# A change to a kernel

A Trainium2 kernel in raw Bass. Each change is traced through the code before it is run; then its result is given, and at the end why.

## The inputs

From the reference program:

~~~python
D_MODEL = 2048
BATCH = 1
SEQ = 256
DEPTH = 1
DEC_BATCH = 8
DEC_SEQ = 1
PAST_LEN = 2048
PAGE_SIZE = 128
HEAD_DIM = 64
N_HEADS_A = 16
N_KV_A = 2
G_A = N_HEADS_A // N_KV_A
N_HEADS_B = 16
D_A = N_HEADS_A * HEAD_DIM
D_B = N_HEADS_B * HEAD_DIM
D_MIX = D_A + D_B
D_IN = D_A + 2 * N_KV_A * HEAD_DIM + 3 * D_B
WINDOW_A = 128
DILATIONS = ((128, 1), (512, 4), (2048, 16))
WINDOW_B_MAX = 2048
ROT_DIM = HEAD_DIM // 4
ROPE_THETA = 500000.0
D_FF = 5632
CONV_W = 3
BLOCK = 128
EPS = 1e-6
NEG = -1e30
kernel_name = 'hymba_swa_sink_dilated_convffn_step'
_drawn_inputs = setup_inputs
def setup_inputs(seed: int = 0) -> dict:
    key = jax.random.key(seed)
    ks = jax.random.split(key, 24)
    def nrm(k, shape, scale):
        return jax.random.normal(k, shape, jnp.float32) * scale
    na = min(WINDOW_A, PAST_LEN)
    nbf = min(WINDOW_B_MAX, PAST_LEN)
    return {
        'x_prompt': nrm(ks[0], (BATCH, SEQ, D_MODEL), 1.0),
        'x_sample': nrm(ks[1], (DEC_BATCH, DEC_SEQ, D_MODEL), 1.0),
        'cache_a_k': nrm(ks[2], (DEPTH, DEC_BATCH, na, N_KV_A, HEAD_DIM), 1.0),
        'cache_a_v': nrm(ks[3], (DEPTH, DEC_BATCH, na, N_KV_A, HEAD_DIM), 1.0),
        'cache_b_k': nrm(ks[4], (DEPTH, DEC_BATCH, nbf, N_HEADS_B, HEAD_DIM), 1.0),
        'cache_b_v': nrm(ks[5], (DEPTH, DEC_BATCH, nbf, N_HEADS_B, HEAD_DIM), 1.0),
        'state_conv': nrm(ks[6], (DEPTH, DEC_BATCH, CONV_W - 1, D_FF), 1.0),
        'w_in': nrm(ks[7], (DEPTH, D_MODEL, D_IN), D_MODEL ** -0.5),
        'w_out': nrm(ks[8], (DEPTH, D_MIX, D_MODEL), D_MIX ** -0.5),
        'attn_sinks': nrm(ks[9], (DEPTH, N_KV_A, G_A), 0.5),
        'g_out_a': 1.0 + nrm(ks[10], (DEPTH, D_A), 0.05),
        'g_out_b': 1.0 + nrm(ks[11], (DEPTH, D_B), 0.05),
        'g_pre_mix': 1.0 + nrm(ks[12], (DEPTH, D_MODEL), 0.05),
        'g_post_mix': 1.0 + nrm(ks[13], (DEPTH, D_MODEL), 0.05),
        'g_pre_ffn': 1.0 + nrm(ks[14], (DEPTH, D_MODEL), 0.05),
        'g_post_ffn': 1.0 + nrm(ks[15], (DEPTH, D_MODEL), 0.05),
        'w_gate': nrm(ks[16], (DEPTH, D_MODEL, D_FF), D_MODEL ** -0.5),
        'w_up': nrm(ks[17], (DEPTH, D_MODEL, D_FF), D_MODEL ** -0.5),
        'conv_w': nrm(ks[18], (DEPTH, CONV_W, D_FF), CONV_W ** -0.5),
        'conv_b': nrm(ks[19], (DEPTH, D_FF), 0.02),
        'w_down': nrm(ks[20], (DEPTH, D_FF, D_MODEL), D_FF ** -0.5),
    }
def setup_inputs(seed=0):
    import zlib
    import numpy as np
    out = dict(_drawn_inputs(seed))
    spreads = {}
    factors = {'attn_sinks': 4.401, 'conv_b': 4.979}
    for name, (base, spread) in spreads.items():
        noise = np.random.default_rng([zlib.crc32(name.encode()), seed]).standard_normal(out[name].shape)
        drawn = base * np.exp(spread * noise) if base else spread * noise
        out[name] = __import__('jax').numpy.asarray(drawn.astype(out[name].dtype))
    for name, factor in factors.items():
        out[name] = (out[name] * factor).astype(out[name].dtype)
    return out
~~~

## The kernel

This version passes the check below. Parts that the changes do not touch are left out, as marked.

~~~python
from contextlib import ExitStack
import numpy as np
import concourse.bass as bass
from concourse import mybir
F32 = mybir.dt.float32
F32R = mybir.dt.float32r
ALU = mybir.AluOpType
ACT = mybir.ActivationFunctionType
AX = mybir.AxisListType
P = 128
D_MODEL, D_FF = 2048, 5632
HD, H_A, KV_A, H_B = 64, 16, 2, 16
SEQ, NDEC, PAST = 256, 8, 2048
TOK = SEQ + NDEC
# ... lines 15 to 18 left out
NEG = 1e30
MT = D_MODEL // P
OT = 8
FT = D_FF // P
CH = 1024
RING = 4
G_IN = 17
G_OUT = D_MODEL // 256
G_FF = D_FF // 256
N_IN, N_OUTA, N_OUTB, N_GU, N_DOWN = G_IN * 4, G_OUT * 2, G_OUT * 2, G_FF * 8, 2 * FT
# ... lines 29 to 35 stand in the diff
B_OUTB = STEPS
B_GU = B_OUTB + N_OUTB
B_DOWN = B_GU + N_GU
KEYS_B = 320
KB = KEYS_B + 1
KA = WINDOW_A + 1
KSPLIT_B = ((0, 128), (128, 256), (256, KB))
KSPLIT_A = ((0, 65), (65, KA))
C_GPM, C_GQM, C_GPF, C_GQF = 0, 16, 32, 48
C_GOUT = 64
C_CW = 80
# ... lines 47 to 51 left out
T_MA, T_MB, T_COS, T_SIN, T_MD = 0, 384, 768, 768 + TOK, 768 + 2 * TOK
N_TAB = T_MD + KB
# ... lines 54 to 59 left out
GROUPS = groups_in()
GI = {(kind, t): gi for gi, (kind, t, _) in enumerate(GROUPS)}
def q_group(T):
    return GI[("qB", T)] if T < 4 else GI[("qA", T - 4)]
def group_end(gi):
    return 4 * (gi + 1) if gi < G_IN else N_IN + 2 * (gi - G_IN + 1)
# ... lines 66 to 82 stand in the diff
    "aload": [63],
    "A": [57, 58, 59, 60, 61, 62, 63, 64, 65, 66, 67, 68, 69, 70, 71, 72],
    "aS": [70],
    "aT": [71],
    "aR": [74],
# ... lines 88 to 92 left out
def make_plan():
    plan = {n: [] for n in range(-1, N_ATT + 1)}
    add = lambda n, *s: plan[n].append(s)
    for gi in range(G_IN):
        add(4 * gi + 4, "evac", gi)
    for g in range(G_OUT):
        add(N_IN + 2 * g + 2, "evac", G_IN + g)
    add(2, "ss")
# ... lines 101 to 108 stand in the diff
            add(s0 + STEP["T"][t], "T", t, a)
# ... lines 110 to 122 stand in the diff
        add(STEP["W0"][j], "W", 0, j)
    add(STEP["ND0"][0], "ND", 0)
    add(53, "vtr", 4)
    add(54, "vdec")
# ... lines 127 to 142 left out
    return plan
PLAN = make_plan()
ORDER = {}
for _n in sorted(PLAN):
# ... lines 147 to 153 stand in the diff
    return MISC.index((kind,) + args)
class Line:
    def __init__(self, eng, sem):
        self.eng, self.sem, self.n, self.at = eng, sem, 0, 0
    def do(self, ins):
        ins.then_inc(self.sem, 1)
        self.n += 1
        return self.n
    def need(self, n):
        self.eng.wait_ge(self.sem, self.at + n)
    def step(self, ins):
        self.need(self.do(ins))
    def loop(self, i, per):
        self.at, self.start, self.per = i * per, self.n, per
    def end(self, trips):
        assert self.n - self.start == self.per
        self.at = 0
# ... lines 171 to 177 stand in the diff
            return ctx.enter_context(nc.semaphore(name))
        def sb(name, shape, dt=F32, into=ctx):
            return into.enter_context(nc.sbuf_tensor(name, shape, dt))
        xT = sb("xT", [P, MT, TOK])
# ... lines 182 to 185 left out
        ident = sb("ident", [P, P])
        ones = sb("ones", [P, P])
        eps = sb("eps", [P, 1])
        rB = sb("rB", [P, TOK])
# ... lines 190 to 196 left out
        with ExitStack() as att:
            def sa(name, shape, dt=F32):
                return sb(name, shape, dt, att)
            tab = sa("tab", [P, N_TAB])
            oBh = sa("oBh", [P, OT, TOK], F32R)
            oBl = sa("oBl", [P, OT, TOK], F32R)
            qs = sa("qs", [P, 2, 2, TOK])
            ks = sa("ks", [P, 2, 2, TOK])
# ... lines 205 to 212 stand in the diff
            vnA = sa("vnA", [P, 2, P])
            onat = sa("onat", [P, 2, OT * P])
            Sm = sa("Sm", [P, 2, 384])
            PT = sa("PT", [P, 2, 384])
            r1 = sa("r1", [P, 2, TOK])
            sh = sa("sh", [P, 2, TOK])
            junk = sh[:, :, 0:256]
# ... lines 220 to 228 stand in the diff
                KtA = sb("KtA", [P, NDEC, KA], F32, a2)
                VtA = sb("VtA", [65, 2, NDEC, P], F32, a2)
                aSc = sb("aSc", [65, 256], F32, a2)
# ... lines 232 to 241 stand in the diff
            gl = sb("gl", [P, FT, TOK], F32R, ffn)
            U = sb("U", [P, 2, NU], F32, ffn)
            cv = sb("cv", [P, 2, NU - 2], F32, ffn)
            ge = sb("ge", [P, 2, TOK], F32, ffn)
# ... lines 246 to 249 left out
        U_dec = U[:, :, SEQ + 2:NU].rearrange("p k (s c) -> p k s c", c=3)
        def per_head(c):
            return small[:, c:c + 16].rearrange("p (t b a) -> p t b a", t=2, b=2)
        mn, ll, es, rl = (per_head(c) for c in (0, 16, 32, 48))
# ... lines 254 to 260 stand in the diff
        x_landed = [sem(f"x_landed{c}") for c in range(4)]
        gains_landed, par_landed = sem("gains_landed"), sem("par_landed")
        tab_landed = sem("tab_landed")
# ... lines 264 to 271 left out
        evac_done = sem("evac_done")
        misc_ready = sem("misc_ready")
        misc_free = sem("misc_free")
# ... lines 275 to 280 left out
        o_taken = sem("o_taken")
        sinkarg_ready = sem("sinkarg_ready")
        sinkexp_ready = sem("sinkexp_ready")
# ... lines 284 to 294 stand in the diff
        od_sq = sem("od_sq")
# ... lines 296 to 302 stand in the diff
        x1_ready, h2h_ready, h2l_ready = sem("x1_ready"), sem("h2h_ready"), sem("h2l_ready")
        sum_ready = sem("sum_ready")
        rB_ready = sem("rB_ready")
# ... lines 306 to 322 left out
        def _(sp):
            def load(c, src):
                n, slot, _ = c
# ... lines 326 to 366 stand in the diff
            for c in range(1, 4):
                sp.dma_start(xT[:, 4 * c:4 * c + 4], d["x"][:, 4 * c:4 * c + 4]).then_inc(x_landed[c], 16)
                load(chunk(0, 0, 4, c), d["w_in"][GROUPS[0][2], c])
            sp.dma_start(par[:, C_CW:], d["par"][:, C_CW:]).then_inc(par_landed, 16)
            sp.dma_start(ident[:], d["ident"]).then_inc(tab_landed, 16)
# ... lines 372 to 379 stand in the diff
            with sp.Fori(0, G_FF) as i:
                for j in range(4):
                    load(chunk(B_GU, i, 8, j), d["w_gate"][i * 4 + j])
# ... lines 383 to 387 left out
            for jj in (0, 1, 5, 2, 3, 6, 4, 7):
                sp.wait_ge(out_ready[jj], 1)
                sp.dma_start(d["out_y"][:, 2 * jj:2 * jj + 2], yT[:, 2 * jj:2 * jj + 2]).then_inc(stored, 16)
            sp.wait_ge(stored, 16 * (MT // 2))
        @block.scalar
        def _(act):
            line = Line(act, act_line)
            def split(c):
# ... lines 396 to 399 left out
                nc.scalar.copy(wh[:, slot], raw[:, slot]).then_inc(hi_ready, 1)
            def free_misc(ins):
                ins.then_inc(misc_free, 1)
            def stage(kind, *a):
                if kind == "ss":
                    act.wait_ge(misc_ready, misc(kind, *a) + 1)
                    act.wait_ge(const_ready, 1)
                    free_misc(nc.scalar.activation(rms[:], ps[:, B_M, 0:TOK], ACT.Sqrt, bias=eps[:], scale=1.0 / D_MODEL))
                elif kind == "vtr":
                    T, = a
                    act.wait_ge(misc_ready, misc(kind, *a) + 1)
                    if 2 <= T < 4:
                        act.wait_ge(pv_ready, number("V", T - 2, 3))
                    if T == 4:
                        nc.scalar.copy(vnA[:], ps[:, B_M, 0:256].rearrange("p (b c) -> p b c", b=2)).then_inc(misc_free, 1)
                    else:
                        nc.scalar.copy(vn[:, T % 2], ps[:, B_M].rearrange("p (b c) -> p b c", b=2)).then_inc(misc_free, 1)
# ... lines 417 to 431 stand in the diff
                    p = n % 2
                    act.wait_ge(masked_ready, n)
                    line.do(nc.scalar.activation(Sm[:, p, 0:P], Sm[:, p, 0:P], ACT.Exp, scale=-1.0,
                                                 bias=mn[:, T % 2, 0, h:h + 1], accum_out=ll[:, T % 2, 0, h:h + 1]))
                    nc.scalar.activation(Sm[:, p, P:384], Sm[:, p, P:384], ACT.Exp, scale=-1.0,
                                         bias=mn[:, T % 2, 1, h:h + 1],
                                         accum_out=ll[:, T % 2, 1, h:h + 1]).then_inc(exp_ready, 1)
                elif kind == "T":
# ... lines 440 to 443 left out
                    nc.scalar.copy(PT[:, n % 2], ps[:, B_T, 0:384]).then_inc(pt_copied, 1)
# ... lines 445 to 448 left out
                elif kind == "aS":
                    act.wait_ge(misc_ready, misc(kind, *a) + 1)
                    line.do(nc.scalar.copy(aSc[0:65, 0:128], ps[0:65, B_M, 0:128]))
                    nc.scalar.copy(aSc[0:64, 128:256], ps[0:64, B_M, 128:256]).then_inc(misc_free, 1)
                elif kind == "aT":
                    act.wait_ge(a_min, 1)
                    nc.scalar.activation(aP[:], ps[:, B_M, 0:KA], ACT.Exp, scale=-1.0, bias=amn,
                                         accum_out=al).then_inc(misc_free, 1)
                    nc.scalar.activation(aes, aes, ACT.Exp).then_inc(a_exp, 1)
                elif kind == "aR":
# ... lines 459 to 480 stand in the diff
                    for b in range(2):
                        for c in range(2):
                            k = line.do(nc.scalar.activation(
# ... lines 484 to 489 left out
                    nc.scalar.activation(rm2, ss2, ACT.Sqrt, bias=eps[:], scale=1.0 / (OT * P)).then_inc(norm_a, 1)
                elif kind == "W":
                    X, j = a
                    act.wait_ge(misc_ready, misc(kind, *a) + 1)
                    dst = oBh[:, j, 0:SEQ] if X == 0 else hh[:, j, 0:SEQ]
                    nc.scalar.activation(dst, ps[:, B_M, 0:SEQ], ACT.Copy,
                                         scale=par[:, C_GOUT + 8 * X + j:C_GOUT + 8 * X + j + 1]).then_inc(oh_ready, 1)
                elif kind == "ND":
                    X, = a
                    act.wait_ge(od_sum, X + 1)
                    nc.scalar.activation(rd[:, 1], rd[:, 0], ACT.Sqrt, bias=eps[:], scale=1.0 / (OT * P)).then_inc(norm_a, 1)
                    act.wait_ge(od_gained, X + 1)
                    dst = oBh[:, :, SEQ:TOK] if X == 0 else hh[:, 0:OT, SEQ:TOK]
                    nc.scalar.copy(dst, od[:, 3]).then_inc(oh_ready, 1)
# ... lines 504 to 506 left out
            for j in range(MT):
                if j % 4 == 0:
                    act.wait_ge(x_landed[j // 4], 16)
                nc.scalar.activation(hh[:, j], xT[:, j], ACT.Copy,
                                     scale=par[:, C_GPM + j:C_GPM + j + 1]).then_inc(xh_ready, 1)
# ... lines 512 to 540 left out
            for jj in range(MT // 2):
                act.wait_ge(x1_ready, jj + 1)
                for j in (2 * jj, 2 * jj + 1):
                    nc.scalar.activation(hh[:, j], xT[:, j], ACT.Copy,
                                         scale=par[:, C_GPF + j:C_GPF + j + 1]).then_inc(h2h_ready, 1)
            def ffn_gate(i, first):
# ... lines 547 to 554 left out
                if first:
                    act.wait_ge(sum_ready, 2)
                    nc.scalar.activation(rms[:], ps[:, B_M, 0:TOK], ACT.Sqrt, bias=eps[:],
                                         scale=1.0 / D_MODEL).then_inc(norm_a, 1)
                act.wait_ge(u_ready, i + 1)
                for k in range(2):
                    nc.scalar.activation(cv[:, k], U[:, k, 0:NU - 2], ACT.Identity,
                                         scale=par[:, bass.ds(i * 2 + (C_CW + k), 1)],
# ... lines 563 to 592 left out
            nc.scalar.activation(rms[:], ps[:, 4, 0:TOK], ACT.Sqrt, bias=eps[:], scale=1.0 / D_MODEL).then_inc(norm_a, 1)
        @block.vector
        def _(dve):
# ... lines 596 to 601 left out
            def wide(x, n=2):
                return x.unsqueeze(1).to_broadcast([x.shape[0], n, x.shape[1]])
# ... lines 604 to 609 left out
            def evac(gi):
                dve.wait_ge(weights_used, group_end(gi))
                b = 2 * (gi % 2)
                src = ps[:, b:b + 2, 0:TOK]
                if gi >= G_IN:
                    g = gi - G_IN
                    V.tensor_copy(yT[:, 2 * g:2 * g + 2], src).then_inc(evac_done, 1)
                    return
                kind, t, _ = GROUPS[gi]
# ... lines 619 to 625 stand in the diff
                    line.do(V.tensor_copy(kdup[0:64, 1], kA[64:128]))
                    V.tensor_copy(kdup[64:128, 1], kA[64:128]).then_inc(evac_done, 1)
# ... lines 628 to 634 stand in the diff
                    line.step(rotate(qs[:, t % 2], src, 2, -SCALE))
                    kv = t // 2
                    for half in range(2):
# ... lines 638 to 641 left out
                        if half == 0:
                            line.do(ins)
                        else:
                            ins.then_inc(evac_done, 1)
# ... lines 646 to 660 stand in the diff
                elif kind == "ss":
                    dve.wait_ge(misc_free, misc(kind, *a) + 1)
                    dve.wait_ge(misc_ready, misc(kind, *a) + 1)
                    dve.wait_ge(tab_landed, 32)
                    dve.wait_ge(par_landed, 16)
                    line.do(V.tensor_scalar(sinkn, par[:, C_SINK:C_SINK + H_A + 1], -1.0, None, ALU.mult))
                    line.step(V.reciprocal(rB[:], rms[:]))
# ... lines 668 to 674 stand in the diff
                    p = n % 2
                    dve.wait_ge(scores_ready, n)
                    if n > 2:
# ... lines 678 to 685 left out
                    V.tensor_tensor_reduce(
                        out=Sm[:, p, P:384], in0=ps[:, B_S, P:384], in1=tab[:, m + P:m + 384], scale=1.0, scalar=init,
                        op0=ALU.add, op1=ALU.min, accum_out=mn[:, T % 2, 1, h:h + 1]).then_inc(masked_ready, 1)
                elif kind == "L":
# ... lines 690 to 692 left out
                    V.tensor_tensor(es[:, T % 2], mn[:, T % 2], wide(sk), ALU.add).then_inc(sinkarg_ready, 1)
                elif kind == "O":
# ... lines 695 to 697 left out
                    if T >= 4:
                        dve.wait_ge(misc_ready, misc("W", 0, 2 * (T - 4) + 1) + 1)
# ... lines 700 to 704 left out
                    for b in range(2):
                        ins = V.tensor_tensor(
# ... lines 707 to 713 left out
                elif kind == "aT":
                    dve.wait_ge(misc_ready, misc(kind, *a) + 1)
# ... lines 716 to 721 left out
                    V.tensor_scalar(aP[:], aP[:], ari, None, ALU.mult).then_inc(a_p, 1)
                elif kind == "aV":
                    dve.wait_ge(misc_ready, misc(kind, *a) + 1)
                    o = ps[:, B_M, 0:P].rearrange("p (s h) -> p s h", h=H_A)
                    for kv in range(2):
                        for half in range(2):
# ... lines 728 to 730 left out
                            if (kv, half) == (1, 1):
                                ins.then_inc(misc_free, 1)
                            else:
# ... lines 734 to 751 stand in the diff
                    V.tensor_scalar(bP[:], bP[:], bri, None, ALU.mult).then_inc(b_p, 1)
                elif kind == "N":
                    X, = a
                    dve.wait_ge(norm_a, 2 * X + 1)
# ... lines 756 to 762 left out
                elif kind == "W":
                    X, j = a
                    dve.wait_ge(oh_ready, number_oh(kind, *a))
                    hi = oBh[:, j, 0:SEQ] if X == 0 else hh[:, j, 0:SEQ]
                    lo = oBl[:, j, 0:SEQ] if X == 0 else hh[:, OT + j, 0:SEQ]
                    V.scalar_tensor_tensor(lo, ps[:, B_M, 0:SEQ], par[:, C_GOUT + 8 * X + j:C_GOUT + 8 * X + j + 1],
                                           hi.bitcast(F32), ALU.mult, ALU.subtract).then_inc(misc_free, 1)
# ... lines 770 to 776 stand in the diff
                    dve.wait_ge(misc_ready, misc(kind, *a) + 1)
                    V.tensor_reduce(rd[:, 0], ps[:, B_M, 0:OT * NDEC].rearrange("p (j s) -> p s j", s=NDEC),
                                    AX.X, ALU.add).then_inc(od_sum, 1)
                    dve.wait_ge(norm_a, 2 * X + 2)
# ... lines 781 to 783 left out
                    V.tensor_tensor(od[:, 3], od[:, 2], g, ALU.mult).then_inc(od_gained, 1)
                    dve.wait_ge(oh_ready, number_oh(kind, *a))
                    dve.wait_ge(od_gained, X + 1)
                    hi = oBh[:, :, SEQ:TOK] if X == 0 else hh[:, 0:OT, SEQ:TOK]
                    lo = oBl[:, :, SEQ:TOK] if X == 0 else hh[:, OT:2 * OT, SEQ:TOK]
                    V.tensor_tensor(lo, od[:, 3], hi.bitcast(F32), ALU.subtract).then_inc(misc_free, 1)
# ... lines 790 to 792 left out
            for j in range(MT):
                dve.wait_ge(xh_ready, j + 1)
                V.scalar_tensor_tensor(hl[:, j], xT[:, j], par[:, C_GPM + j:C_GPM + j + 1],
                                       hh[:, j].bitcast(F32), ALU.mult, ALU.subtract).then_inc(xl_ready, 1)
# ... lines 797 to 831 left out
            def ffn(i, first):
# ... lines 833 to 846 left out
                for tap in (1, 2):
                    for k in range(2):
                        ins = V.scalar_tensor_tensor(
# ... lines 850 to 873 left out
            for half in range(2):
# ... lines 875 to 880 left out
                for m in range(8):
                    dve.wait_ge(ysq2_ready, 8 * half + m + 1)
                    j = 8 * half + m
                    V.tensor_scalar(yT[:, j], ps[:, (m + 4) % 8, 0:TOK], par[:, C_GQF + j:C_GQF + j + 1], None,
                                    ALU.mult).then_inc(down_v, 1)
            dve.wait_ge(norm_a, 7)
            V.reciprocal(rB[:], rms[:]).then_inc(rB_ready, 1)
# ... lines 888 to 894 left out
        def _(pool):
            line = Line(pool, pool_line)
            G = nc.gpsimd
            def stage(kind, *a):
                if kind == "evac":
                    gi, = a
                    if gi >= G_IN:
                        return
                    what, t, _ = GROUPS[gi]
                    if what == "kvA":
                        pool.wait_ge(evac_done, gi + 1)
                        G.dma_start(d["out_ka"], kA[:]).then_inc(other_stored, 16)
                        G.dma_start(d["out_va"], vT[:, 0]).then_inc(v_stored, 16)
                    elif what == "kB":
                        pool.wait_ge(evac_done, gi + 1)
                        G.dma_start(d["out_kb"][t], ks[:, t % 2]).then_inc(kv_stored[t % 2], 16)
# ... lines 911 to 932 stand in the diff
                    G.tensor_copy(KtA[:, :, 64], kA[:, SEQ:TOK]).then_inc(aq_ready, 1)
# ... lines 934 to 939 stand in the diff
                                ALU.mult).then_inc(xsq_ready, 1)
            for n in range(N_ATT + 1):
                for s in PLAN[n]:
                    stage(*s)
            def clear_squares():
                G.memset(sqa[:], 0.0).then_inc(ysq_used, 1)
            def add_squares(c, k):
                pool.wait_ge(ysq_ready, k + (8 * c + 1))
                pool.wait_ge(ysq_used, k + (SUMS * c + 1))
                src = sq2 if c == 1 and k % 2 else sq[:]
                G.tensor_tensor(sqa[:], sqa[:], src, ALU.add).then_inc(ysq_used, 1)
            pool.wait_ge(misc_free, len(MISC))
# ... lines 952 to 958 left out
            for jj in range(OWN, MT // 2):
                y2 = yT[:, 2 * jj:2 * jj + 2]
                G.tensor_tensor(y2, y2, rB[:].unsqueeze(1).to_broadcast([P, 2, TOK]), ALU.mult).then_inc(yr_ready, 1)
# ... lines 962 to 1000 left out
        def _(pe):
# ... lines 1002 to 1018 left out
            def take_misc(kind, *a):
                n = misc(kind, *a)
                if n:
                    pe.wait_ge(misc_free, n)
            def stage(kind, *a):
                if kind == "ss":
                    pe.wait_ge(const_ready, 2)
                    for j in range(MT):
                        if j % 4 == 0:
# ... lines 1028 to 1042 stand in the diff
                    pe.wait_ge(evac_done, GI[("vB", T) if T < 4 else ("kvA", 0)] + 1)
                    take_misc(kind, *a)
                    w = 2 if T < 4 else 1
                    for b in range(2):
# ... lines 1047 to 1049 left out
                    ins.then_inc(misc_ready, 1)
                elif kind == "vdec":
                    take_misc(kind, *a)
                    nc.tensor.transpose(ps[0:NDEC, B_M, 0:P], vT[:, 0, SEQ:TOK], ident[:]).then_inc(misc_ready, 1)
                elif kind == "S":
                    T, h = a
                    n = number(kind, *a)
                    pe.wait_ge(evac_done, (GI[("kB", T)] if T < 4 else q_group(T)) + 1)
# ... lines 1058 to 1091 left out
                elif kind == "aS":
# ... lines 1093 to 1099 left out
                    ins.then_inc(misc_ready, 1)
                elif kind == "aT":
# ... lines 1102 to 1105 left out
                    ins.then_inc(misc_ready, 1)
                elif kind == "aR":
# ... lines 1108 to 1111 left out
                    ins.then_inc(misc_ready, 1)
                elif kind == "aV":
                    pe.wait_ge(VtA_full, 16)
                    take_misc(kind, *a)
                    for s in range(NDEC):
                        for c, (k0, k1) in enumerate(KSPLIT_A):
                            ins = nc.tensor.matmul(ps[:, B_M, H_A * s:H_A * s + H_A], VtA[0:k1 - k0, c, s],
# ... lines 1119 to 1130 stand in the diff
                    pe.wait_ge(onat_scaled, X + 1)
                    take_misc(kind, *a)
                    for b in range(2):
                        ins = nc.tensor.transpose(ps[:, B_M, P * b:P * b + P], onat[:, b, P * j:P * j + P], ident[:])
                    ins.then_inc(misc_ready, 1)
                elif kind == "ND":
                    X, = a
                    pe.wait_ge(od_sq, X + 1)
                    take_misc(kind, *a)
                    nc.tensor.matmul(ps[:, B_M, 0:OT * NDEC], ones[:], od[:, 1].rearrange("p j s -> p (j s)"),
                                     start=True, stop=True).then_inc(misc_ready, 1)
# ... lines 1142 to 1149 left out
            for n in range(N_ATT):
                if n < N_IN:
                    gi, c = n // 4, n % 4
                    if c == 0 and gi >= 2:
                        pe.wait_ge(evac_done, gi - 1)
# ... lines 1155 to 1227 left out
def shape_tables():
    tab = np.zeros((P, N_TAB), np.float32)
# ... lines 1230 to 1254 left out
    return np.array(sorted(dist, reverse=True))
def kernel(**inputs):
# ... lines 1257 to 1259 left out
    asc = np.ascontiguousarray
# ... lines 1261 to 1263 left out
    arrays = {
# ... lines 1265 to 1270 left out
    arrays["par"] = asc(np.concatenate([
# ... lines 1272 to 1274 left out
        st.reshape(P, FT * 2 * NDEC), np.broadcast_to(sinks, (P, H_A)), np.tile(sinks, NDEC)[:, None],
    ], axis=1))
# ... lines 1277 to 1280 left out
    for n in ("w_gate", "w_up"):
        w = v[n][0].reshape(4, 4, P, G_FF, 256)
        arrays[n] = asc(w.transpose(3, 0, 2, 1, 4)).reshape(4 * G_FF, P, CH)
    w = v["w_down"][0].reshape(FT, P, 2, CH)
    arrays["w_down"] = asc(w.transpose(2, 0, 1, 3)).reshape(2 * FT, P, CH)
    k = v["cache_a_k"][0].reshape(NDEC, WINDOW_A, P).transpose(2, 0, 1)
# ... lines 1287 to 1296 stand in the diff
    }
# ... lines 1298 to 1305 stand in the diff
    kb, vb = (r[n].transpose(3, 0, 2, 1).reshape(TOK, H_B, HD) for n in ("out_kb", "out_vb"))
    cv = r["out_conv"].transpose(1, 0, 2).reshape(D_FF, 2 + 2 * NDEC)
    last = SEQ - WINDOW_A
# ... lines 1309 to 1317 left out
~~~

## The check

Each version is built for the chip and then run in the instruction-level simulator with its race detector on. The run must end, and the outputs must be finite and agree with the reference within bounds. A version can fail by a data race, a semaphore race, a deadlock, NaN or inf, wrong values, a read of memory that it has not written, or a refusal by the build. The simulator fills memory that was never written with NaN and refuses most reads of bytes that still belong to an earlier tile. The race detector takes semaphore waits and drains, with what follows from them, as order. Queue order serves between TensorE's matmuls and transposes, except in the row-tile case below; on another engine it does not order a compute instruction's write after an earlier compute instruction's read, whatever the distance. It also counts as data races, when nothing orders them, two engines on one PSUM bank and 32-partition quadrant, reads included; two matmuls from different row tiles of one tiling mode into one bank and quadrant; and two Pool instructions in which different Q7 cores both read or both write the same 16 partitions, the cores being counted from each operand's start partition. A wait on an engine's compute instruction covers its earlier compute instructions. Most reads of SBUF or PSUM bytes last written under another tensor's name are refused, padding included.

## Change 1, to the kernel above

~~~diff
--- before.py
+++ after.py
@@ -29,7 +29,6 @@
 CHUNKS = N_IN + N_OUTA + N_OUTB + N_GU + N_DOWN
 SUMS = MT // 2
 OWN = 2
-AHEAD = 6
 OUT_V = 5
 STEPS = N_IN + N_OUTA
 N_ATT = STEPS
@@ -66,17 +65,13 @@
 STEP = {
     "T": [1, 1, 1, 1, 1, 1, 1, 1],
     "V": [2, 2, 2, 2, 2, 2, 2, 2],
-    "qI": [-3, 2],
-    "mul": [-2, 4],
-    "bS": [2, 6],
-    "bT": [3, 11],
-    "pO": [3, 11],
-    "pI": [3, 12],
-    "bM": [7, 15],
-    "bV": [8, 16],
+    "qsel": [-3, -3],
+    "vdx": [1],
+    "bS": [-2, 3],
+    "bR": [0, 5],
+    "bV": [3, 8],
     "gap": [3, 3, 3, 2],
     "s": [1, 2, 2, 1],
-    "qk": [-3],
     "N0": [59],
     "W0": [60, 61, 62, 62, 64, 65, 66, 67],
     "ND0": [67],
@@ -101,8 +96,8 @@
     for t in range(4):
         e = 12 * t + 12
         gap = STEP["gap"][t]
-        add(e + STEP["qk"][0], "qk", t)
         add(e + 1, "vtr", t)
+        add(e + STEP["vdx"][0], "vdx", t)
         for a in range(4):
             s0 = e + STEP["s"][t] + gap * a
             add(s0, "S", t, a)
@@ -110,13 +105,9 @@
             add(s0 + STEP["V"][t], "V", t, a)
         add(s0 + STEP["V"][t], "O", t)
         for v in range(2):
-            add(e + STEP["qI"][v], "qI", 2 * t + v)
-            add(e + STEP["mul"][v], "mul", 2 * t + v)
+            add(e + STEP["qsel"][v], "qsel", 2 * t + v)
             add(e + STEP["bS"][v], "bS", 2 * t + v)
-            add(e + STEP["bT"][v], "bT", 2 * t + v)
-            add(e + STEP["pO"][v], "pO", 2 * t + v)
-            add(e + STEP["pI"][v], "pI", 2 * t + v)
-            add(e + STEP["bM"][v], "bM", 2 * t + v)
+            add(e + STEP["bR"][v], "bR", 2 * t + v)
             add(e + STEP["bV"][v], "bV", 2 * t + v)
     add(STEP["N0"][0], "N", 0)
     for j in range(OT):
@@ -147,7 +138,7 @@
     for _s in PLAN[_n]:
         ORDER.setdefault(_s[0], []).append(_s[1:])
 MISC = [s for n in sorted(PLAN) for s in PLAN[n]
-        if s[0] in ("ss", "qk", "vtr", "vdec", "aS", "aT", "aR", "aV", "W", "ND", "bT")]
+        if s[0] in ("ss", "vtr", "vdx", "vdec", "aS", "aT", "aR", "aV", "W", "ND", "bS", "bR", "bV")]
 def number(kind, *args):
     return ORDER[kind].index(args) + 1
 def misc(kind, *args):
@@ -171,7 +162,7 @@
         self.n = self.start + trips * self.per
 def number_oh(kind, *args):
     return [s for n in sorted(PLAN) for s in PLAN[n] if s[0] in ("W", "ND")].index((kind,) + args) + 1
-def build(nc, d, q_dram, p_dram):
+def build(nc, d):
     ctx = ExitStack()
     with ctx:
         def sem(name):
@@ -205,8 +196,9 @@
             vT = sa("vT", [P, 2, TOK])
             vn = sa("vn", [P, 2, 2, 256])
             vdec = sa("vdec", [NDEC, P])
-            qk = sa("qk", [NDEC, 512])
-            vself = sa("vself", [P, 4, 2, NDEC])
+            v8 = sa("v8", [NDEC, 256])
+            Qsel = sa("Qsel", [P, 2, 260])
+            pT = sa("pT", [P, 384])
             qA = sa("qA", [P, NDEC, H_A])
             kA = sa("kA", [P, TOK])
             kdup = sa("kdup", [P, KV_A, TOK])
@@ -220,9 +212,8 @@
             small = sa("small", [P, 128])
             od = sa("od", [P, 4, OT, NDEC])
             rd = sa("rd", [P, 3, NDEC])
-            bSc = sa("bSc", [P, 48])
-            bSm = sa("bSm", [16, KB])
-            bP = sa("bP", [16, KB])
+            bSm = sa("bSm", [P, KB])
+            bP = sa("bP", [P, KB])
             with ExitStack() as a2:
                 xsq = sb("xsq", [P, MT, TOK], F32, a2)
             with ExitStack() as a2:
@@ -232,10 +223,8 @@
                 aP = sb("aP", [P, KA], F32, a2)
                 aPT = sb("aPT", [65, 256], F32, a2)
             with ExitStack() as a2:
-                Kd = sb("Kd", [P, 3, NDEC, P], F32, a2)
-                qb = sb("qb", [P, NDEC, P], F32, a2)
-                Vd = sb("Vd", [P, NDEC, KB], F32, a2)
-                Pb = sb("Pb", [P, NDEC, KB], F32, a2)
+                Kt = sb("Kt", [P, 2, NDEC, KB], F32, a2)
+                Vk = sb("Vk", [P, 3, NDEC, P], F32, a2)
         NU = SEQ + 2 + 3 * NDEC
         with ExitStack() as ffn:
             gh = sb("gh", [P, FT, TOK], F32R, ffn)
@@ -254,7 +243,7 @@
         ss4 = small[:, 64:68].rearrange("p (b c) -> p b c", b=2)
         ss2, rm2, ri2 = small[:, 68:70], small[:, 70:72], small[:, 72:74]
         amn, al, aes, ari = (small[:, c:c + 1] for c in (74, 75, 76, 77))
-        bmn, bl, bri = (small[0:16, c:c + 1] for c in (78, 79, 80))
+        bmn, bl, bri = (small[:, c:c + 1] for c in (78, 79, 80))
         sinkn = small[:, 82:82 + H_A + 1]
         ps = ctx.enter_context(nc.psum_tensor("ps", [P, 8, 512], F32))
         B_S, B_T, B_O, B_M = 4, 5, 6, 7
@@ -284,11 +273,9 @@
         kv_stored = [sem(f"kv_stored{c}") for c in range(2)]
         v_stored = sem("v_stored")
         KtA_landed, VtA_landed, VtA_full = sem("KtA_landed"), sem("VtA_landed"), sem("VtA_full")
-        Kd_landed, Kd_full, Vd_landed = sem("Kd_landed"), sem("Kd_full"), sem("Vd_landed")
-        q_out, qb_landed, p_out, Pb_landed = sem("q_out"), sem("qb_landed"), sem("p_out"), sem("Pb_landed")
-        kq_ready = sem("kq_ready")
-        bS_ready, bV_ready = sem("bS_ready"), sem("bV_ready")
-        vp_ready = sem("vp_ready")
+        Kt_landed = [sem(f"Kt_landed{c}") for c in range(2)]
+        Vk_landed, Vk_full = sem("Vk_landed"), sem("Vk_full")
+        qsel_ready = sem("qsel_ready")
         norm_a = sem("norm_a")
         onat_scaled = sem("onat_scaled")
         oh_ready = sem("oh_ready")
@@ -296,7 +283,6 @@
         od_sum = sem("od_sum")
         od_gained = sem("od_gained")
         aq_ready = sem("aq_ready")
-        zero_ready = sem("zero_ready")
         a_min, a_exp, a_p = sem("a_min"), sem("a_exp"), sem("a_p")
         b_exp, b_p = sem("b_exp"), sem("b_p")
         ysq_ready, ysq_used = sem("ysq_ready"), sem("ysq_used")
@@ -326,41 +312,6 @@
                 if not isinstance(n, int) or n >= RING:
                     sp.wait_ge(lo_ready, n - (RING - 1))
                 sp.dma_start(raw[:, slot], src).then_inc(raw_landed[slot], 16)
-            def stage(kind, *a):
-                if kind == "ss":
-                    sp.wait_ge(misc_ready, misc("ss") + 1)
-                    sp.wait_ge(zero_ready, 1)
-                    load_K(0)
-                    load_V(0)
-                elif kind == "bS" and a[0] + 1 < OT:
-                    load_K(a[0] + 1)
-                elif kind == "bM" and a[0] + 1 < OT:
-                    load_V(a[0] + 1)
-                elif kind == "qI":
-                    u, = a
-                    t, v = u // 2, u % 2
-                    sp.wait_ge(misc_free, misc("qk", t) + 1)
-                    sp.dma_start(Kd[64:65, 2], qk[:, 256 + P * v:256 + P * v + P]).then_inc(Kd_full, 16)
-                    sp.wait_ge(q_out, 16 * (t + 1))
-                    sp.dma_start(qb[:], q_dram[t, :, P * v:P * v + P].unsqueeze(0).to_broadcast([P, NDEC, P])
-                                 ).then_inc(qb_landed, 16)
-                elif kind == "pI":
-                    u, = a
-                    sp.wait_ge(p_out, 16 * (u + 1))
-                    if u:
-                        sp.wait_ge(bV_ready, u)
-                    for h in range(2):
-                        src = p_dram[u].rearrange("(s h) k -> h s k", h=2)[h].unsqueeze(0)
-                        sp.dma_start(Pb[64 * h:64 * h + 64], src.to_broadcast([64, NDEC, KB])).then_inc(Pb_landed, 16)
-            def load_K(u):
-                if u:
-                    sp.wait_ge(bS_ready, u)
-                sp.dma_start(Kd[:, 0:2], d["kb"][u, :, 0:2]).then_inc(Kd_landed, 16)
-                sp.dma_start(Kd[0:64, 2], d["kb"][u, 0:64, 2]).then_inc(Kd_landed, 16)
-            def load_V(u):
-                if u:
-                    sp.wait_ge(vp_ready, u)
-                sp.dma_start(Vd[:, :, 0:KEYS_B], d["vb"][u]).then_inc(Vd_landed, 16)
             sp.dma_start(par[:, 0:C_CW], d["par"][:, 0:C_CW]).then_inc(gains_landed, 16)
             sp.dma_start(xT[:, 0:4], d["x"][:, 0:4]).then_inc(x_landed[0], 16)
             load(chunk(0, 0, 4, 0), d["w_in"][GROUPS[0][2], 0])
@@ -372,8 +323,6 @@
             sp.dma_start(tab[:], d["tab"]).then_inc(tab_landed, 16)
             for n in range(4, N_IN):
                 load(chunk(n, 0, 4, 0), d["w_in"][GROUPS[n // 4][2], n % 4])
-                for s in PLAN.get(n - AHEAD, ()):
-                    stage(*s)
             with sp.Fori(0, (N_OUTA + N_OUTB) // 4) as i:
                 for j in range(4):
                     load(chunk(N_IN, i, 4, j), d["w_out"][i * 4 + j])
@@ -417,15 +366,12 @@
                 elif kind == "vdec":
                     act.wait_ge(misc_ready, misc(kind) + 1)
                     nc.scalar.copy(vdec[:], ps[0:NDEC, B_M, 0:P]).then_inc(misc_free, 1)
-                elif kind == "qk":
+                elif kind == "vdx":
                     t, = a
                     act.wait_ge(misc_ready, misc(kind, *a) + 1)
                     if t:
-                        act.wait_ge(q_out, 16 * t)
-                        act.wait_ge(Kd_full, 16 * 2 * t)
-                    nc.scalar.copy(qk[:], ps[0:NDEC, B_M]).then_inc(misc_free, 1)
-                    act.wait_ge(misc_free, misc(kind, *a) + 1)
-                    act.dma_start(q_dram[t], qk[:, 0:256]).then_inc(q_out, 16)
+                        act.wait_ge(Vk_full, 16 * 2 * t)
+                    nc.scalar.copy(v8[:], ps[0:NDEC, B_M, 0:256]).then_inc(misc_free, 1)
                 elif kind == "S":
                     T, h = a
                     n = number(kind, *a)
@@ -459,22 +405,24 @@
                     act.wait_ge(misc_ready, misc(kind, *a) + 1)
                     line.do(nc.scalar.copy(aPT[0:65, 0:128], ps[0:65, B_M, 0:128]))
                     nc.scalar.copy(aPT[0:64, 128:256], ps[0:64, B_M, 128:256]).then_inc(misc_free, 1)
-                elif kind == "bT":
+                elif kind == "bS":
                     u, = a
                     act.wait_ge(misc_free, misc(kind, *a) + 1)
+                    if u:
+                        act.wait_ge(misc_ready, misc("bR", u - 1) + 1)
                     nc.scalar.activation(bP[:], bSm[:], ACT.Exp, scale=-1.0, bias=bmn, accum_out=bl).then_inc(b_exp, 1)
-                elif kind == "pO":
-                    u, = a
-                    act.wait_ge(b_p, u + 1)
-                    act.dma_start(p_dram[u], bP[:]).then_inc(p_out, 16)
+                elif kind == "bR":
+                    act.wait_ge(misc_ready, misc(kind, *a) + 1)
+                    line.do(nc.scalar.copy(pT[:, 0:256], ps[:, B_M, 0:256]))
+                    nc.scalar.copy(pT[0:65, 256:384], ps[0:65, B_M, 256:384]).then_inc(misc_free, 1)
                 elif kind == "bV":
                     u, = a
-                    act.wait_ge(vp_ready, u + 1)
-                    for s in range(NDEC):
-                        ins = nc.scalar.activation(Pb[:, s], Pb[:, s], ACT.Identity, accum_out=od[:, 0, u, s:s + 1])
-                        if s < NDEC - 1:
+                    act.wait_ge(misc_ready, misc(kind, *a) + 1)
+                    for h in range(2):
+                        ins = nc.scalar.copy(od[64 * h:64 * h + 64, 0, u], ps[64 * h:64 * h + 64, B_M, h:h + 15:2])
+                        if h == 0:
                             line.do(ins)
-                    ins.then_inc(bV_ready, 1)
+                    ins.then_inc(misc_free, 1)
                 elif kind == "N":
                     X, = a
                     act.wait_ge(o_taken, 4 * X + 4)
@@ -619,7 +567,7 @@
                 if kind == "kvA":
                     line.step(rotate(kA[:].unsqueeze(1), src[:, 0:1], 1, 1.0))
                     dve.wait_ge(v_stored, 16 * 4)
-                    dve.wait_ge(misc_ready, misc("vtr", 3) + 1)
+                    dve.wait_ge(misc_ready, misc("vdx", 3) + 1)
                     line.do(V.tensor_tensor(vT[:, 0], src[:, 1], rB[:], ALU.mult))
                     line.do(V.tensor_copy(kdup[0:64, 0], kA[0:64]))
                     line.do(V.tensor_copy(kdup[64:128, 0], kA[0:64]))
@@ -628,7 +576,7 @@
                 elif kind == "qB":
                     if t >= 2:
                         dve.wait_ge(scores_ready, number("S", t - 2, 3))
-                        dve.wait_ge(misc_ready, misc("qk", t - 2) + 1)
+                        dve.wait_ge(qsel_ready, 3 * (2 * t - 2))
                     rotate(qs[:, t % 2], src, 2, -SCALE).then_inc(evac_done, 1)
                 elif kind == "qA":
                     dve.wait_ge(scores_ready, number("S", t + 2, 3))
@@ -646,15 +594,14 @@
                 elif kind == "kB":
                     if t >= 2:
                         dve.wait_ge(scores_ready, number("S", t - 2, 3))
-                        dve.wait_ge(misc_ready, misc("qk", t - 2) + 1)
+                        dve.wait_ge(qsel_ready, 3 * (2 * t - 2))
                         dve.wait_ge(kv_stored[t % 2], 16)
                     rotate(ks[:, t % 2], src, 2, 1.0).then_inc(evac_done, 1)
                 else:
                     if t:
                         dve.wait_ge(v_stored, 16 * t)
-                        dve.wait_ge(misc_ready, misc("vtr", t - 1) + 1)
-                    line.step(V.tensor_tensor(vT[:], src, wide(rB[:]), ALU.mult))
-                    V.tensor_copy(vself[:, t], vT[:, :, SEQ:TOK]).then_inc(evac_done, 1)
+                        dve.wait_ge(misc_ready, misc("vdx", t - 1) + 1)
+                    V.tensor_tensor(vT[:], src, wide(rB[:]), ALU.mult).then_inc(evac_done, 1)
             def stage(kind, *a):
                 if kind == "evac":
                     evac(*a)
@@ -668,7 +615,6 @@
                     line.do(V.tensor_tensor(tab[:, T_COS:T_COS + TOK], tab[:, T_COS:T_COS + TOK], rB[:], ALU.mult))
                     line.do(V.tensor_tensor(tab[:, T_SIN:T_SIN + TOK], tab[:, T_SIN:T_SIN + TOK], rB[:], ALU.mult))
                     line.step(V.memset(qA[:], 0.0))
-                    V.memset(Kd[64:128, 2], 0.0).then_inc(zero_ready, 1)
                 elif kind == "S":
                     T, h = a
                     n = number(kind, *a)
@@ -734,18 +680,11 @@
                                 line.do(ins)
                 elif kind == "bS":
                     u, = a
-                    dve.wait_ge(kq_ready, u + 1)
-                    if u:
-                        dve.wait_ge(misc_ready, misc("bT", u - 1) + 1)
-                    V.tensor_reduce(bSc[:], Kd[:].rearrange("p c s (h e) -> p (c s h) e", h=2), AX.X,
-                                    ALU.add).then_inc(bS_ready, 1)
-                elif kind == "bT":
-                    u, = a
                     dve.wait_ge(misc_ready, misc(kind, *a) + 1)
                     if u:
-                        dve.wait_ge(p_out, 16 * u)
+                        dve.wait_ge(b_exp, u)
                     V.tensor_tensor_reduce(
-                        out=bSm[:], in0=ps[0:16, B_M, 0:KB], in1=tab[0:16, T_MD:T_MD + KB], scale=1.0, scalar=NEG,
+                        out=bSm[:], in0=ps[:, B_M, 0:KB], in1=tab[:, T_MD:T_MD + KB], scale=1.0, scalar=NEG,
                         op0=ALU.add, op1=ALU.min, accum_out=bmn).then_inc(misc_free, 1)
                     dve.wait_ge(b_exp, u + 1)
                     line.step(V.reciprocal(bri, bl))
@@ -770,7 +709,7 @@
                 elif kind == "ND":
                     X, = a
                     if X == 0:
-                        dve.wait_ge(bV_ready, OT)
+                        dve.wait_ge(misc_free, misc("bV", OT - 1) + 1)
                     else:
                         dve.wait_ge(misc_free, misc("aV") + 1)
                     V.tensor_tensor(od[:, 1], od[:, 0], od[:, 0], ALU.mult).then_inc(od_sq, 1)
@@ -911,22 +850,43 @@
                     elif what == "vB":
                         pool.wait_ge(evac_done, gi + 1)
                         G.dma_start(d["out_vb"][t], vT[:]).then_inc(v_stored, 16)
-                elif kind == "mul":
+                elif kind == "ss":
+                    pool.wait_ge(misc_ready, misc(kind) + 1)
+                    load_K(0)
+                    load_V(0)
+                    load_K(1)
+                elif kind == "qsel":
                     u, = a
-                    pool.wait_ge(Kd_landed, 32 * (u + 1))
-                    pool.wait_ge(Kd_full, 16 * (u + 1))
-                    pool.wait_ge(qb_landed, 16 * (u + 1))
-                    G.tensor_tensor(Kd[:], Kd[:], qb[:].unsqueeze(1).to_broadcast([P, 3, NDEC, P]),
-                                    ALU.mult).then_inc(kq_ready, 1)
-                elif kind == "bM":
+                    t, v = u // 2, u % 2
+                    pool.wait_ge(Kt_landed[v], 16 * (t + 1))
+                    pool.wait_ge(evac_done, GI[("kB", t)] + 1)
+                    if u:
+                        pool.wait_ge(qsel_ready, 3 * u)
+                    G.tensor_copy(Kt[:, v, :, KEYS_B], ks[:, t % 2, v, SEQ:TOK]).then_inc(qsel_ready, 1)
+                    place = Qsel[:, v].rearrange("p (q r) -> p q r", q=2)
+                    q2 = qs[:, t % 2, v, SEQ:TOK].rearrange("p (q j) -> p q j", q=2)
+                    for h in range(2):
+                        pool.wait_ge(qsel_ready, 3 * u + 1 + h)
+                        G.tensor_copy(place[64 * h:64 * h + 64, :, h:h + 97:32],
+                                      q2[64 * h:64 * h + 64]).then_inc(qsel_ready, 1)
+                elif kind == "bS":
                     u, = a
-                    pool.wait_ge(Vd_landed, 16 * (u + 1))
-                    pool.wait_ge(evac_done, GI[("vB", u // 2)] + 1)
-                    line.step(G.tensor_copy(Vd[:, :, KEYS_B], vself[:, u // 2, u % 2]))
-                    pool.wait_ge(Pb_landed, 32 * (u + 1))
-                    G.tensor_tensor(Pb[:], Pb[:], Vd[:], ALU.mult).then_inc(vp_ready, 1)
+                    if u + 2 < OT:
+                        pool.wait_ge(misc_ready, misc(kind, *a) + 1)
+                        load_K(u + 2)
+                elif kind == "vdx":
+                    t, = a
+                    pool.wait_ge(misc_free, misc(kind, *a) + 1)
+                    load_vself(2 * t)
+                elif kind == "bV":
+                    u, = a
+                    if u + 1 < OT:
+                        pool.wait_ge(misc_ready, misc(kind, *a) + 1)
+                        load_V(u + 1)
+                        if u % 2 == 0:
+                            load_vself(u + 1)
                 elif kind == "aload":
-                    pool.wait_ge(bV_ready, OT)
+                    pool.wait_ge(misc_ready, misc("bV", OT - 1) + 1)
                     G.dma_start(KtA[:], d["ka"]).then_inc(KtA_landed, 16)
                     G.dma_start(VtA[0:64], d["va"]).then_inc(VtA_landed, 16)
                     pool.wait_ge(KtA_landed, 16)
@@ -934,6 +894,15 @@
                     pool.wait_ge(VtA_landed, 16)
                     pool.wait_ge(misc_free, misc("vdec") + 1)
                     G.dma_start(VtA[64:65, 0], vdec[:]).then_inc(VtA_full, 16)
+            def load_K(u):
+                G.dma_start(Kt[:, u % 2], d["kb"][u]).then_inc(Kt_landed[u % 2], 16)
+            def load_V(u):
+                G.dma_start(Vk[:, 0:2], d["vb"][u, :, 0:2]).then_inc(Vk_landed, 16)
+                G.dma_start(Vk[0:64, 2], d["vb"][u, 0:64, 2]).then_inc(Vk_landed, 16)
+            def load_vself(u):
+                v = u % 2
+                G.dma_start(Vk[64:65, 2], v8[:, P * v:P * v + P]).then_inc(Vk_full, 16)
+            G.memset(Qsel[:], 0.0)
             for c in range(4):
                 pool.wait_ge(x_landed[c], 16)
                 G.tensor_tensor(xsq[:, 4 * c:4 * c + 4], xT[:, 4 * c:4 * c + 4], xT[:, 4 * c:4 * c + 4],
@@ -1028,15 +997,12 @@
                             pe.wait_ge(xsq_ready, j // 4 + 1)
                         ins = nc.tensor.matmul(ps[:, B_M, 0:TOK], ones[:], xsq[:, j], start=j == 0, stop=j == MT - 1)
                     ins.then_inc(misc_ready, 1)
-                elif kind == "qk":
+                elif kind == "vdx":
                     t, = a
-                    pe.wait_ge(tab_landed, 32)
-                    pe.wait_ge(evac_done, GI[("kB", t)] + 1)
+                    pe.wait_ge(evac_done, GI[("vB", t)] + 1)
                     take_misc(kind, *a)
-                    for c, src in enumerate((qs, ks)):
-                        for m in range(2):
-                            ins = nc.tensor.transpose(ps[0:NDEC, B_M, 256 * c + P * m:256 * c + P * m + P],
-                                                      src[:, t % 2, m, SEQ:TOK], ident[:])
+                    for m in range(2):
+                        ins = nc.tensor.transpose(ps[0:NDEC, B_M, P * m:P * m + P], vT[:, m, SEQ:TOK], ident[:])
                     ins.then_inc(misc_ready, 1)
                 elif kind == "vtr":
                     T, = a
@@ -1119,12 +1085,34 @@
                                                    aPT[0:k1 - k0, P * c + H_A * s:P * c + H_A * s + H_A],
                                                    start=c == 0, stop=c == 1)
                     ins.then_inc(misc_ready, 1)
-                elif kind == "bT":
-                    pe.wait_ge(bS_ready, a[0] + 1)
+                elif kind == "bS":
+                    u, = a
+                    pe.wait_ge(qsel_ready, 3 * (u + 1))
+                    take_misc(kind, *a)
+                    v = u % 2
+                    for q in range(2):
+                        for j in range(4):
+                            ins = nc.tensor.matmul(ps[32 * j:32 * j + 32, B_M, 0:KB],
+                                                   Qsel[:, v, P * q + 32 * j:P * q + 32 * j + 32],
+                                                   Kt[:, v, 4 * q + j], start=q == 0, stop=q == 1)
+                    ins.then_inc(misc_ready, 1)
+                elif kind == "bR":
+                    u, = a
+                    pe.wait_ge(b_p, u + 1)
                     take_misc(kind, *a)
                     for c, (k0, k1) in enumerate(KSPLIT_B):
-                        ins = nc.tensor.transpose(ps[0:16, B_M, k0:k1], bSc[0:k1 - k0, 16 * c:16 * c + 16],
-                                                  ident[0:k1 - k0, 0:k1 - k0])
+                        ins = nc.tensor.transpose(ps[0:k1 - k0, B_M, P * c:P * c + P], bP[:, k0:k1], ident[:])
+                    ins.then_inc(misc_ready, 1)
+                elif kind == "bV":
+                    u, = a
+                    pe.wait_ge(Vk_landed, 32 * (u + 1))
+                    pe.wait_ge(Vk_full, 16 * (u + 1))
+                    take_misc(kind, *a)
+                    for s in range(NDEC):
+                        r = 32 * (s % 4) + 2 * (s // 4)
+                        for c, (k0, k1) in enumerate(KSPLIT_B):
+                            ins = nc.tensor.matmul(ps[:, B_M, 2 * s:2 * s + 2], Vk[0:k1 - k0, c, s],
+                                                   pT[0:k1 - k0, P * c + r:P * c + r + 2], start=c == 0, stop=c == 2)
                     ins.then_inc(misc_ready, 1)
                 elif kind == "W":
                     X, j = a
@@ -1287,10 +1275,11 @@
     arrays["ka"] = asc(np.concatenate([k[:, :, 0:64], np.zeros((P, NDEC, 1), np.float32), k[:, :, 64:]], axis=2))
     arrays["va"] = asc(v["cache_a_v"][0].reshape(NDEC, 2, 64, P).transpose(2, 1, 0, 3))
     rows = PAST - rows_b_dist()
-    k = v["cache_b_k"][0][:, rows].reshape(NDEC, KEYS_B, OT, P)
+    k = v["cache_b_k"][0][:, rows].reshape(NDEC, KEYS_B, OT, P).transpose(2, 3, 0, 1)
+    arrays["kb"] = asc(np.concatenate([k, np.zeros((OT, P, NDEC, 1), np.float32)], axis=3))
+    k = v["cache_b_v"][0][:, rows].reshape(NDEC, KEYS_B, OT, P)
     k = np.concatenate([k, np.zeros((NDEC, 384 - KEYS_B, OT, P), np.float32)], axis=1)
-    arrays["kb"] = asc(k.reshape(NDEC, 3, P, OT, P).transpose(3, 2, 1, 0, 4))
-    arrays["vb"] = asc(v["cache_b_v"][0][:, rows].reshape(NDEC, KEYS_B, OT, P).transpose(2, 3, 0, 1))
+    arrays["vb"] = asc(k.reshape(NDEC, 3, P, OT, P).transpose(3, 2, 1, 0, 4))
     outs = {
         "out_y": (P, MT, TOK), "out_ka": (P, TOK), "out_va": (P, TOK),
         "out_kb": (4, P, 2, TOK), "out_vb": (4, P, 2, TOK), "out_conv": (P, FT, 2 + 2 * NDEC),
@@ -1298,8 +1287,7 @@
     nc = bacc.Bacc("TRN2", target_bir_lowering=False, num_devices=1)
     d = {n: nc.dram_tensor("in_" + n, a.shape, F32, kind="ExternalInput").ap() for n, a in arrays.items()}
     d.update({n: nc.dram_tensor(n, s, F32, kind="ExternalOutput").ap() for n, s in outs.items()})
-    build(nc, d, nc.dram_tensor("q_dram", (4, NDEC, 256), F32, kind="Internal").ap(),
-          nc.dram_tensor("p_dram", (OT, 16, KB), F32, kind="Internal").ap())
+    build(nc, d)
     r = run_bass_kernel_spmd(nc, [{"in_" + n: a for n, a in arrays.items()}], core_ids=[0]).results[0]
     y = r["out_y"].transpose(2, 1, 0).reshape(TOK, D_MODEL)
     ka, va = r["out_ka"].T.reshape(TOK, KV_A, HD), r["out_va"].T.reshape(TOK, KV_A, HD)
~~~

### Trace

1. The diff, hunk by hunk.
- `AHEAD` goes; `STEP` and `make_plan` lose qk, qI, mul, bT, pO, pI, bM and gain qsel, vdx, bR; `MISC` gains vdx, bS, bR, bV (all on bank `B_M` = 7).
- `build` loses `q_dram`, `p_dram`.
- Buffers: `v8` [8,256], `Qsel` [128,2,260], `pT` [128,384] are new; `bSm`, `bP`, `bmn`, `bl`, `bri` grow to 128 partitions; `Kt` [128,2,8,321] and `Vk` [128,3,8,128] replace Kd, qb, Vd, Pb.
- Semaphores: `Kt_landed[2]`, `Vk_landed`, `Vk_full`, `qsel_ready` replace the old set.
- SP: its `stage`, `load_K`, `load_V` go.
- ACT: vdx copy into `v8`; bS exp; bR copy into `pT`; bV copy into `od[:, 0, u]`.
- DVE: evac waits moved to vdx and `qsel_ready`; `vself` and the Kd memset go; bS reduces PSUM; ND waits on `misc_free`.
- Pool: ss, qsel, bS, vdx, bV stages; loads; `G.memset(Qsel[:], 0.0)`.
- PE: vdx transposes; bS, bR, bV.
- Host: layouts of `kb`, `vb` swapped.

2. Space. The old union held Kd 12288 + qb 4096 + Vd 10272 + Pb 10272 = 36928 bytes per partition. The new one holds Kt 20544 + Vk 12288 = 32832. New: v8 1024 + Qsel 2080 + pT 1536 = 4640; gone: qk 2048 + vself 256 + bSc 192 = 2496. Growth is at most about 2 KiB; the total cannot be formed from the printed lines.

3. Plan for t=0, e=12: qsel(0) and qsel(1) at 9, bS(0) 10, bR(0) 12, vtr(0) and vdx(0) 13, bS(1) and bV(0) 15 (bV(0) added first), bR(1) 17, bV(1) 20. For t=1: qsel 21, bS(2) 22. The last, bV(7), is at 56, ahead of ND0 at 67 and aload at 63. The contents of `GROUPS` are left out.

4. Who writes `Qsel` before the first read, and is the write ordered? The first writer is `G.memset(Qsel[:], 0.0)`, all 128 partitions, with no `then_inc` and no `line.step`. The next Pool instructions are the four `xsq` products, each ending in `.then_inc(xsq_ready, 1)`. The second writer is `G.tensor_copy(place[64 * h:64 * h + 64, :, h:h + 97:32], ...)` in qsel(0). For h=1 it starts at partition 64, so by the check's counting cores 0 to 3 write partitions 64 to 127, which cores 4 to 7 wrote in the memset. The Trainium skill, "GPSIMD Engine Reference", warns that consecutive Pool instructions are no barrier between cores, so a semaphore is needed. The check states that a wait on an engine's compute instruction covers its earlier compute instructions. PE waits `xsq_ready >= j // 4 + 1` in ss, then increments `misc_ready`; Pool's ss stage waits `misc_ready >= misc("ss") + 1`. That chain orders the memset before every qsel. Also `pool.wait_ge(qsel_ready, 3 * u + 1 + h)` waits on a later Pool instruction directly. Closed twice.

5. `qsel_ready` counts. Each qsel increments 3 times, each after a wait on the previous one: u=0 waits 1, 2; u=1 waits 3, 4, 5; u=7 waits 21, 22, 23 and ends at 24. PE bS(u) waits 3(u+1). DVE qB/kB with t=2 waits 6, covering qsel(0), qsel(1), the readers of slot 0; t=3 waits 12. One engine increments, in chained order.

6. Reads in qsel. `qs[:, t % 2, v]` is read after `evac_done >= GI[("kB", t)] + 1`; the removed PE qk stage used this wait for both tensors, and the S stage relies on it too, so qB precedes kB, though `groups_in` is left out.

7. Is `Qsel[:, v]` overwritten while bS(u-2) reads it? qsel(u) waits `Kt_landed[v] >= 16 * (t + 1)`; that load is issued in Pool's bS(u-2) stage after `misc_ready >= misc("bS", u-2) + 1`, the last matmul. The same wait orders `load_K(u + 2)` after the reads of `Kt[:, v]`, and after qsel(u)'s column-320 write through `qsel_ready`. One load per semaphore is in flight. The first loads follow the ss matmuls that read the aliased `xsq`.

8. Indices. `place` has q stride 130; h=1 slice 1:98:32 gives 1, 33, 65, 97, four values. Column = 130q + h + 32j. The q=1 matmul reads columns 128 + 32j onward, so its data sits at local columns 2, 3; q=0 at 0, 1. Columns 128, 129 stay zero. Row of sequence s = 4q + j, head h: 32j + 2q + h, matching `r = 32 * (s % 4) + 2 * (s // 4)`. Unused rows score 0, finite.

9. PSUM in bS. Four groups, one per quadrant of bank 7, each with `start` at q=0. The Trainium skill, "PSUM — Partial Sum Buffer", states that groups in different quadrants are independent. K is 128, a single row tile. N = 321 fits the bank. In bV each sequence's three matmuls finish before the next `start`, and bits cleared leave data. The K=65 chunk starts at partition 0, as do the others.

10. Mask operand. DVE now reads `tab[:, T_MD:T_MD + KB]` on 128 partitions rather than 16. `tab` is loaded whole, so all bytes are written. What rows 16 to 127 hold is set in `shape_tables`, whose lines are left out.

11. Softmax chain. DVE bS(u) waits `misc_ready` and `b_exp >= u` before rewriting `bSm`, `bmn`. ACT waits `misc_free >= misc("bS") + 1`, and for u>0 on bR(u-1)'s transposes, the last readers of `bP`; those followed `b_p`, which also covers DVE's read of `bl`. PE bR waits `b_p >= u + 1`. bR writes columns 256:384 on partitions 0:65 only, and ACT copies just those. `pT` is rewritten in bR(u) after `misc_ready` passes bV(u-1); bV reads it after `take_misc`, which covers bR's `misc_free`. Each misc stage increments `misc_free` once, gated by `misc_ready`.

12. V loads. `Vk_landed`: load_V(u) adds 32, issued after bV(u-1)'s matmuls; PE waits 32(u+1), both DMAs. `Vk_full`: load_vself(0) at vdx(0), (1) at bV(0), (2) at vdx(1), up to (7) at bV(6): 8 × 16. Does load_vself(2) overwrite row 64 under bV(1)? Pool waits `misc_free >= misc("vdx", 1) + 1`, step 25, after bV(1) at 20. Can the count be met by mixed increments? load_vself(u+1) is issued only after bV(u), which waited 16(u+1). ACT vdx(t) waits 32t before rewriting `v8`. `Vk[0:64, 2]` and `Vk[64:65, 2]` are disjoint, and bV reads rows 0:65.

13. Deadlock around bV(0). PE at 15 needs load_vself(0): Pool's vdx at 13 needs ACT's copy, which needs PE vdx at 13. Pool's earlier stages need kB(0) and vB(0) evacs, placed no later than step 12. qsel(2) at 21 needs load_K(2), issued at 10. No cycle appears.

14. bV output. `ps[64h:64h+64, B_M, h:h + 15:2]` picks 8 columns 2s + h, the head's own 64 dimensions. ND waits `misc_free` past bV(7). aload waits bV(7)'s matmuls, after the last reads of Kt and Vk. vT rewrites wait on vdx, which follows vtr in `MISC`.

15. Forecast. No traced access is unordered and the indices agree with the host layouts. The riskiest new access is the cross-core write into `Qsel` after the unsignalled memset, closed by `pool.wait_ge(qsel_ready, 3 * u + 1 + h)` and the `xsq_ready` chain. Residual risk lies in the unseen mask rows and in space. The version is expected to pass.

Verdict before the run: it passes the check (chance of passing: 66 in 100).

### Result

The version passed the check. It also gave the right result on a Trainium2 chip.

## Why change 1 passed

A near version failed with a data race:

~~~text
RaceCondition: Serialization hazard (Pool instruction with Q7 core 4 reading SBUF partitions 64-79 then Pool instruction with Q7 core 0 reading SBUF partitions 64-79): the earlier instruction is Pool instruction #16 and engine Pool is only synchronized with Pool instructions through #10 when the current instruction issues; two Q7 cores both reading, or both writing, the same 16 SBUF partitions at the same time can corrupt data and hang the Pool engine (seen on trn2 hardware). Make the Pool engine wait for the earlier instruction's completion before it issues the current one.
Earlier instruction:
[cut]
~~~

From that version to this one:

~~~diff
--- before.py
+++ after.py
@@ -861,8 +861,11 @@
                     pool.wait_ge(Kt_landed[v], 16 * (t + 1))
                     pool.wait_ge(evac_done, GI[("kB", t)] + 1)
+                    if u:
+                        pool.wait_ge(qsel_ready, 3 * u)
                     G.tensor_copy(Kt[:, v, :, KEYS_B], ks[:, t % 2, v, SEQ:TOK]).then_inc(qsel_ready, 1)
                     place = Qsel[:, v].rearrange("p (q r) -> p q r", q=2)
                     q2 = qs[:, t % 2, v, SEQ:TOK].rearrange("p (q j) -> p q j", q=2)
                     for h in range(2):
+                        pool.wait_ge(qsel_ready, 3 * u + 1 + h)
                         G.tensor_copy(place[64 * h:64 * h + 64, :, h:h + 97:32],
                                       q2[64 * h:64 * h + 64]).then_inc(qsel_ready, 1)
~~~

The change holds at the Pool `qsel` stage, where three copies run back to back. The first reads `ks[:, t % 2, v, SEQ:TOK]` from partition 0, so core 4 serves partitions 64-79. The h=1 copy reads `q2[64 * h:64 * h + 64]` from partition 64, so core 0 serves them.

The deciding rule comes from the check's description and the message: two Q7 cores may not both read, or both write, the same 16 partitions without a wait, with cores counted from the operand's start partition. The near version lacked both waits. Its message names core 4, then core 0, reading 64-79. The instructions are cut; the pair is likely these two copies.

`pool.wait_ge(qsel_ready, 3 * u + 1 + h)` closes that pair: at u=0, h=1 it waits for 2. `pool.wait_ge(qsel_ready, 3 * u)` closes the reverse pair, the previous h=1 copy against the next `Kt` copy: 3 at u=1, 21 at u=7. A version with only one wait: not run.

The message tells of corruption and hangs seen on trn2; the near version on the chip: not run.

The trace in hindsight. The forecast was right. Steps 4 and 5 decided it: they counted cores from the start partition and ran the `qsel_ready` chain (1, 2; 3, 4, 5; 21, 22, 23). The hazard named, though, was write against write with the memset, not two reads of partitions 64-79. Step 6 never tested those reads across cores, so `3 * u` got no reason.

Step 2 could not form the space total. Steps 6 and 13 rested on the unprinted `GROUPS` order, and step 10 on `shape_tables`. The pass, with right values on the chip, settles space, group order and mask rows 16 to 127.

To carry over. When a change adds consecutive Pool instructions whose operands start at different partitions (0 and 64), map cores from each start partition for the reads as well as the writes, even across different tensors. Then find a Pool wait that covers the earlier instruction, directly or through a later instruction or another engine, or an explicit drain, for every such pair, including the pair that spans two trips of the stage.
